# A change to a kernel

A Trainium2 kernel in raw Bass. Each change is traced through the code before it is run; then its result is given, and at the end why.

## The inputs

From the reference program:

~~~python
D_MODEL = 1024
BATCH = 1
SEQ = 256
DEPTH = 2
GRID_W = 64
CTX_LEN = 256
HEAD_DIM = 64
ATTN_SCALE = HEAD_DIM ** -0.5
BLOCK = 128
N_MIX_HEADS = D_MODEL // HEAD_DIM
A_HEADS = N_MIX_HEADS // 2
A_KV_HEADS = A_HEADS // 4
A_WINDOW = 128
B_HEADS = N_MIX_HEADS - A_HEADS
NA_KH_MAX = 8
NA_KW = 16
NA_QCOLS = 16
NA_KCOLS = 32
C_HEADS = D_MODEL // (2 * HEAD_DIM)
C_VDIM = 2 * HEAD_DIM
ROPE_THETA = 10000.0
ROPE_AXIS_DIM = HEAD_DIM // 2
FF_DIM = 256 * math.ceil(8 * D_MODEL / (3 * 256))
N_EXPERTS = 8
TOP_K = 2
EXPERT_FF = 7 * D_MODEL // 2
LN_EPS = 1e-5
N_EVEN = (DEPTH + 1) // 2
N_ODD = DEPTH // 2
DN_ALPHA = (2 * DEPTH) ** 0.25
DN_BETA = (8 * DEPTH) ** -0.25
MASK_VALUE = -1e30
A_Q = A_HEADS * HEAD_DIM
A_KV = A_KV_HEADS * HEAD_DIM
B_W = B_HEADS * HEAD_DIM
AB_SPLITS = [A_Q, A_Q + A_KV, A_Q + 2 * A_KV, A_Q + 2 * A_KV + B_W, A_Q + 2 * A_KV + 2 * B_W]
AB_IN = A_Q + 2 * A_KV + 3 * B_W
AB_OUT = A_Q + B_W
C_QK = C_HEADS * 2 * HEAD_DIM
~~~

The reference program's inputs, by name, type and shape:

~~~text
x: float32 [1, 256, 1024]
c: float32 [1, 1024]
ctx: float32 [1, 256, 1024]
c_ctx: float32 [1024]
w_mod: float32 [2, 1024, 6144]
b_mod: float32 [2, 6144]
ln_g: float32 [2, 2, 1024]
ln_b: float32 [2, 2, 1024]
w_in_ab: float32 [1, 1024, 2304]
w_out_ab: float32 [1, 1024, 1024]
sink_a: float32 [1, 8]
rpb_b: float32 [1, 8, 15, 31]
w_in_c: float32 [1, 1024, 3072]
w_out_c: float32 [1, 1024, 1024]
lam_c: float32 [1, 4, 64]
subln_c: float32 [1, 128]
w_ffn_up: float32 [1, 1024, 5632]
w_ffn_down: float32 [1, 2816, 1024]
w_router: float32 [1, 1024, 8]
w_exp_up: float32 [1, 8, 1024, 7168]
w_exp_down: float32 [1, 8, 3584, 1024]
~~~

## The kernel

This version passes the check below. Parts that the changes do not touch are left out, as marked.

~~~python
import math
from contextlib import ExitStack
import numpy as np
import concourse.bass as bass
from concourse import mybir
F32 = mybir.dt.float32
F32R = mybir.dt.float32r
U32 = mybir.dt.uint32
I32 = mybir.dt.int32
ALU = mybir.AluOpType
ACT = mybir.ActivationFunctionType
AX = mybir.AxisListType
P = 128
D = 1024
KT = D // P
SEQ = 256
CTX = 256
BLK = 4
TOK = BLK * P
DEPTH = 2
# ... lines 21 to 33 left out
NE = 8
# ... lines 35 to 38 left out
SCALE = HD ** -0.5
# ... lines 40 to 45 left out
LANE = 32
RING = 4
MRING = 7
# ... lines 49 to 51 left out
C_ID, C_ROT, C_MA, C_MB, C_COS, C_SIN, C_IOTA, C_ADD = 0, 128, 256, 768, 832, 1088, 1344, 1352
C_ALL = 1354
NS = 3
BIG = 2 * P
SLOTS = BIG + NS * LANE
PARTS = SEQ // LANE
NC = NE * PARTS
NI = 9
TC, TE = 8, 48
M_TRI, M_IOTA, M_I32, M_ONE, M_SUM = 0, 128, 384, 512, 640
M_THR, M_KEY, M_C, M_E, M_T0, M_KROW, M_3N, M_NI, M_SLOT = 672, 673, 674, 675, 676, 677, 685, 693, 702
CM_ALL = M_SLOT + NS * NI
# ... lines 64 to 95 left out
def item_constants():
# ... lines 97 to 101 left out
    cm[:, M_SUM:M_SUM + LANE] = np.tile(np.eye(LANE, dtype=np.float32), (P // LANE, 1))
# ... lines 103 to 116 left out
def trunk(nc, x, ctx_in, vecs, consts, item_consts, w_mod, ln_g, ln_b, w_in_ab, w_out_ab, sink_a, rpb, w_in_c,
          w_out_c, lam_c, subln, w_up, w_down, w_router, w_eup, w_edown, out):
    ctx = ExitStack()
    with ctx:
# ... lines 121 to 123 left out
        def sem(name):
            return ctx.enter_context(nc.semaphore(name))
        K = 1024
        X = sb("X", [P, BLK, D], F32, 0)
# ... lines 128 to 133 left out
        CN = sb("CN", [P, C_ALL], F32, 112 * K)
# ... lines 135 to 139 left out
        MODC = sb("MODC", [P, DEPTH, 48, 2], F32, o); o += 768
        SINK = sb("SINK", [P, A_HEADS], F32, o); o += 32
        LAMP = sb("LAMP", [P, 4 * HD], F32, o); o += 1024
        SUBC = sb("SUBC", [P, 1], F32, o); o += 32
        SM = sb("SM", [P, 384], F32, o); o += 1536
# ... lines 145 to 167 left out
        LNR = sb("LNR", [P, 2, D], F32, R0 + 72 * K)
        TMP = sb("TMP", [P, 512], F32, R0 + 80 * K)
# ... lines 170 to 181 stand in the diff
        big_at = [q for q, o in enumerate(order) if o[0] == "big"]
        small_at = [q for q, o in enumerate(order) if o[0] != "big"]
        assert CPI % MRING == 0 and len(big_at) == BPI and 2 * MOD_PRE % RING == 0
        FS = sb("FS", [P, KT, NS * LANE], F32, 0)
        SEL = sb("SEL", [P, 2, 640], F32, 3 * K)
# ... lines 187 to 189 left out
        FE = sb("FE", [P, KT, BIG], F32, 52 * K)
# ... lines 191 to 196 left out
        BACK = sb("BACK", [P, 5, 2 * P], F32, 112 * K + 512)
# ... lines 198 to 206 left out
        CM = sb("CM", [P, CM_ALL], F32, R0 + 60 * K)
        o = R0 + 60 * K + 4 * CM_ALL + (-4 * CM_ALL) % 32
        SR = sb("SR", [P, 368], F32, o); o += 4 * 368
        TAB = sb("TAB", [1, 96], I32, o); o += 4 * 96
        SST = sb("SST", [P, 3, 512], F32, o); o += 6144
        YA = sb("YA", [P, 2, 512], F32, o); o += 4096
        YS = sb("YS", [P, NS, 512], F32, o); o += 6144
# ... lines 214 to 219 left out
        SU = lambda g: SM[:, 32 + (g % 2) * 4:36 + (g % 2) * 4]
# ... lines 221 to 241 left out
        POS = SR[:, 144:288].rearrange("p (b c) -> p b c", b=2)
        KEYC, RANK, PRES0, PRES, NIT, IDXC = (SR[0:NC, 288 + i:289 + i] for i in range(6))
        KEYR, CMPR = SR[0:NC, 296:304], SR[0:NC, 304:312]
        CHOICE = SR[0:NC, 320:320 + (NS + 1) * NI]
        GW = SM[:, 224:240].rearrange("p (b e) -> p b e", b=2)
        PS = ctx.enter_context(nc.psum_tensor("PS", [P, 8, 512], F32))
# ... lines 248 to 262 left out
        for nh in range(2):
# ... lines 264 to 266 left out
        for st in range(FT // 2):
# ... lines 268 to 271 left out
        for nh, u, nk, k0 in units:
# ... lines 273 to 278 left out
        for nh in range(2):
# ... lines 280 to 282 left out
        for nh in range(2):
# ... lines 284 to 383 left out
        s_ix = sem("slot_numbers_in_psum")
        s_isel = sem("slot_choice_ready")
# ... lines 386 to 392 stand in the diff
        s_heh = sem("gathered_hi_ready")
        s_he = sem("gathered_split")
        s_bhi = sem("big_weights_hi_ready")
        s_blo = sem("big_weights_lo_ready")
        s_bused = sem("big_chunk_used")
# ... lines 398 to 404 left out
        s_sev = sem("small_sums_copied")
# ... lines 406 to 409 left out
        s_y = sem("expert_out_copied")
        s_gtp = sem("return_matrix_in_psum")
        s_gtc = sem("return_matrix_ready")
        s_sc2 = sem("scattered_in_psum")
        s_myd = sem("expert_out_added")
# ... lines 415 to 521 left out
        def chunk_used(q, i):
            if q < 0:
                q, ahead = q + CPI, 0
            else:
                ahead = 1
            if q in big_at:
                return s_blo, i * BPI + (ahead * BPI + big_at.index(q) + 1)
# ... lines 529 to 537 stand in the diff
            sp.dma_start(VRN[:, :], vecs[112:160, :]).then_inc(s_const, 16)
            sp.dma_start(CN[:, :], consts).then_inc(s_const, 16)
            def load_mod(m):
                l, nb, kh = m // N_MOD, m // 2 % NB_MOD, m % 2
                sp.dma_start(raw("mod", m), w_mod[l, nb, kh]).then_inc(landed("mod", m)[0], 16)
            for c in range(2 * MOD_PRE):
                if c >= RING:
                    sp.wait_ge(s_modused, c - RING + 1)
                load_mod(c)
            order_of = {v: k for k, v in pos.items()}
            for what, c in loads:
                before, cb = order_of[pos[what, c] - RING]
                sp.wait_ge(s_lo if before == "weight" else s_modused, cb + 1)
                if what == "mod":
                    load_mod(c)
                else:
# ... lines 554 to 572 stand in the diff
                sp.wait_ge(s_ln, ln_before[3] + b - 1)
                sp.dma_start(out[0, (b - 2) * P:(b - 1) * P, :], X[:, b, :]).then_inc(s_out, 16)
            sp.wait_ge(s_out, 32)
        @block.gpsimd
        def _(gp):
            gp.memset(ZP[:, :], 0.0).then_inc(s_zp, 1)
            gp.memset(ZERO[:, :], 0.0).then_inc(s_zero, 1)
            gp.memset(ST[:, :, 2:LANE], 0.0).then_inc(s_stz, 1)
# ... lines 581 to 603 left out
            for p in range(3):
                if p % 2 == 0:
                    gp.wait_ge(s_otr, 16 if p == 0 else 20)
                else:
                    gp.wait_ge(s_ln, ln_before[p])
                gp.dma_start(LNR[:, 0, :], ln_g[p // 2, p % 2].partition_broadcast(P)).then_inc(s_lnr, 16)
                gp.dma_start(LNR[:, 1, :], ln_b[p // 2, p % 2].partition_broadcast(P)).then_inc(s_lnr, 16)
                if p == 2:
                    gp.dma_start(CM[:, :], item_consts).then_inc(s_cm, 16)
                    gp.memset(WR[:, :, :], 0.0).then_inc(s_wz, 1)
# ... lines 614 to 622 stand in the diff
        def _(pe):
            mm = nc.tensor.matmul
            def mm3(ps, ah, al, bh, bl, start, stop):
                mm(ps, ah, bh, start=start, stop=False)
# ... lines 627 to 961 left out
            def router():
# ... lines 963 to 985 left out
                mm(PS[:, 2, 8:16], one, MASKS[:, 0, :], start=False, stop=True).then_inc(s_rk, 1)
                pe.wait_ge(s_pr, 1)
                mm(PS[0:NC, 3, 16:24], one[0:NC, 0:NC], CMPR, start=True, stop=True).then_inc(s_nd, 1)
                pe.wait_ge(s_pp, 1)
                mm(PS[0:NC, 3, 24:25], tri[0:NC, 0:NC], PRES, start=True, stop=True).then_inc(s_ix, 1)
                pe.wait_ge(s_isel, 1)
# ... lines 992 to 997 stand in the diff
                for b in range(2):
                    last = mm(PS[:, 7 if dt % 2 == 0 else 1, 0:SLOTS], X[:, 2 + b, dt * P:(dt + 1) * P],
                              SEL[:, b, 0:SLOTS], start=(b == 0), stop=(b == 1))
                last.then_inc(s_gat, 1)
            def scatter(b, bank):
                for n in range(2 + NS):
                    y = YA[:, n, :] if n < 2 else YS[:, n - 2, :]
                    last = mm(PS[:, bank, :], BACK[:, n, b * P:(b + 1) * P], y, start=(n == 0), stop=(n == 1 + NS))
                last.then_inc(s_sc2, 1)
            def experts():
# ... lines 1008 to 1017 stand in the diff
                            pe.wait_ge(s_he, i * 2 + (kh + 1))
                        if st >= 1 and kh == 0:
                            pe.wait_ge(s_bsil if what == "g" else s_bmul, i * (2 * NST) + 2 * st)
                        pe.wait_ge(s_blo, i * BPI + (BPI + a + 1))
# ... lines 1022 to 1028 left out
                        last.then_inc(s_bused, 1)
                    def small_up(st, j, what, kh):
                        n = 6 * st + 3 * (what == "u") + j
                        q = order.index((j, what, st, kh))
# ... lines 1033 to 1040 stand in the diff
                            last = mm(PS[k * LANE:(k + 1) * LANE, 4 + n % 2, :],
                                      FS[:, kh * 4 + k, j * LANE:(j + 1) * LANE], w[:, k, :],
                                      start=(kh == 0), stop=(kh == 1))
                        last.then_inc(s_sused, 1)
                    def small_turn(n):
                        pe.wait_ge(s_sev, i * (6 * NST) + (n + 1))
                        if n >= 1:
                            pe.wait_ge(s_sadd, i * (6 * NST) + n)
                        for ht in range(4):
                            last = nc.tensor.transpose(PS[:, 7, ht * P:(ht + 1) * P],
                                                       SST[:, n % 3, ht * P:(ht + 1) * P], ident)
                        last.then_inc(s_stp, 1)
                    def big_turn(st, s):
# ... lines 1054 to 1063 left out
                    def back_turn(part):
# ... lines 1065 to 1073 left out
                    def big_down(nh, st):
# ... lines 1075 to 1086 left out
                        last.then_inc(s_bused, 1)
                    def small_down(nh, st, j):
# ... lines 1089 to 1176 stand in the diff
                scatter(1, 7)
            h_phase(0)
# ... lines 1179 to 1191 left out
        def _(act):
            fn = nc.scalar.activation
# ... lines 1194 to 1212 left out
            def h_phase(h):
                l, seg = h // 2, 3 * (h % 2)
                act.wait_ge(s_modc, 1 if h == 0 else 3 + MOD_ATT)
                for dt in range(KT):
                    act.wait_ge(s_hps, h_before[h] + dt + 1)
                    for s, lo in ((1, 0), (0, CTX)):
                        if h == 3 and s == 1:
                            continue
                        last = fn(F[:, dt, lo:lo + 256], PS[:, dt % 4, lo:lo + 256], ACT.Identity,
                                  bias=MODC[:, l, seg * 8 + dt, s:s + 1],
                                  scale=MODC[:, l, (seg + 1) * 8 + dt, s:s + 1])
# ... lines 1224 to 1330 left out
            def norm_halves(p):
# ... lines 1332 to 1340 left out
                def modulate(half, dts):
                    for dt in dts:
                        act.wait_ge(s_hps, h_before[h] + half * KT + dt // 2 * 2 + 2)
                        bank, at = half_place(half, dt)
                        fn(F[:, dt, half * CTX:(half + 1) * CTX], PS[:, bank, at:at + CTX], ACT.Identity,
                           bias=MODC[:, l, seg * 8 + dt, 1 - half:2 - half],
                           scale=MODC[:, l, (seg + 1) * 8 + dt, 1 - half:2 - half]).then_inc(s_hf, 1)
# ... lines 1348 to 1420 left out
            def gathered(i, dt):
                act.wait_ge(s_gat, i * KT + (dt + 1))
                ps = PS[:, 7 if dt % 2 == 0 else 1, 0:SLOTS]
                shift, scale = MODC[:, 1, 24 + dt, 0:1], MODC[:, 1, 32 + dt, 0:1]
                fn(FE[:, dt, :], ps[:, 0:BIG], ACT.Identity, bias=shift, scale=scale)
                fn(FS[:, dt, :], ps[:, BIG:SLOTS], ACT.Identity, bias=shift, scale=scale).then_inc(s_gev, 1)
            def gathered_hi(i, kh):
# ... lines 1428 to 1452 stand in the diff
                    act.wait_ge(s_bused, i * BPI + (4 * st + 2))
                    if st >= 1:
                        act.wait_ge(s_bmul, i * (2 * NST) + 2 * st)
                    for s in range(2):
                        fn(MT[:, s, :], PS[:, s, :], ACT.Silu).then_inc(s_bsil, 1)
                def big_copy(st, s):
                    act.wait_ge(s_btp, i * (2 * NST) + (2 * st + s + 1))
                    fn(GA[:, 4 * st:4 * st + 4, s * P:(s + 1) * P],
                       PS[:, 6, :].rearrange("p (k q) -> p k q", k=4), ACT.Copy).then_inc(s_bga, 1)
                def big_product_hi(n):
                    st = n % NST
                    act.wait_ge(s_bused, i * BPI + (4 * NST + max(n - 1, 0)))
                    if n < NST:
                        act.wait_ge(s_bga, i * (2 * NST) + (2 * st + 2))
                    fn(TH[:, n % 2, :, :], GA[:, 4 * st:4 * st + 4, :], ACT.Copy).then_inc(s_th, 1)
                def small_copy(st, at):
                    n = 6 * st + at
                    act.wait_ge(*small_used(at % 3, "gu"[at // 3], st, 1, i))
                    if n >= 3:
                        act.wait_ge(s_stp, i * (6 * NST) + (n - 2))
                    fn(SST[:, n % 3, :], PS[:, 4 + n % 2, :], ACT.Copy).then_inc(s_sev, 1)
                def small_silu(st, j):
                    act.wait_ge(s_sadd, i * (6 * NST) + (6 * st + j + 1))
                    fn(SSIL[:, j, :], SSIL[:, j, :], ACT.Silu).then_inc(s_ssil, 1)
                def back_copy(part):
                    act.wait_ge(s_gtp, i * 3 + (part + 1))
# ... lines 1479 to 1536 stand in the diff
        def _(dve):
            v = nc.vector
# ... lines 1539 to 1585 left out
            def fold(l, seg, j):
                g, b = (VT[:, 112 + 8 * (2 * j + r):120 + 8 * (2 * j + r)].unsqueeze(2).to_broadcast([P, KT, 2])
                        for r in range(2))
                shift, scale = (MODC[:, l, 8 * (seg + r):8 * (seg + r + 1), :] for r in range(2))
# ... lines 1590 to 1625 left out
            def attention0():
# ... lines 1627 to 1629 left out
                def front(gi, b, g):
                    nk = n_keys(0, b)
                    two = b >= 2
                    for j in range(4):
# ... lines 1634 to 1638 left out
                        if two:
                            add = CN[:, C_MA + (b - 2) * SEQ:C_MA + (b - 1) * SEQ] if g < 2 else \
# ... lines 1641 to 1913 left out
            for t in range(PARTS // 2):
                v.scalar_tensor_tensor(pos[:, :, :, t], ranks, 1.0 - t * LANE, MASKS, ALU.add, ALU.mult)
            dve.wait_ge(s_nd, 1)
# ... lines 1917 to 1923 stand in the diff
            dve.wait_ge(s_ix, 1)
            link(v.tensor_copy(IDXC, PS[0:NC, 3, 24:25]))
            v.tensor_scalar(CHOICE[:, 0:NS * NI], CM[0:NC, M_SLOT:M_SLOT + NS * NI], IDXC, PRES,
                            ALU.is_equal, ALU.mult).then_inc(s_isel, 1)
            link(v.tensor_scalar(POS, POS, -1.0, None, ALU.add))
            dve.wait_ge(s_tb, 1)
            n = (NS + 1) * NI
            v.tensor_scalar(TAB[:, TC:TC + n], PS[0:1, 3, 32:32 + n], float(NC), None, ALU.add)
# ... lines 1932 to 1956 stand in the diff
                dve.wait_ge(s_heh, i * 2 + (kh + 1))
                half = slice(4 * kh, 4 * kh + 4)
                v.tensor_tensor(LE[:, half, :], FE[:, half, :], HE[:, half, :].bitcast(F32),
                                ALU.subtract).then_inc(s_he, 1)
            def add_back(part, bank, count):
                dve.wait_ge(s_sc2, count)
                v.tensor_tensor(ACC[part][:, :], ACC[part][:, :], PS[:, bank, :], ALU.add).then_inc(s_myd, 1)
# ... lines 1964 to 1966 left out
            link(v.tensor_scalar(SUD, EXD, 1.0, None, ALU.add))
            link(v.reciprocal(WTOP[:, :, 0], SUD))
# ... lines 1969 to 1979 stand in the diff
                                    ALU.subtract).then_inc(s_blo, 1)
                def big_product(st):
                    dve.wait_ge(s_bused, i * BPI + (4 * st + 4))
                    for s in range(2):
                        dve.wait_ge(s_bsil, i * (2 * NST) + (2 * st + s + 1))
                        if st >= 1:
                            dve.wait_ge(s_btp, i * (2 * NST) + (2 * (st - 1) + s + 1))
                        v.tensor_tensor(AF[:, s, :], MT[:, s, :], PS[:, 2 + s, :], ALU.mult).then_inc(s_bmul, 1)
                def big_product_lo(n):
                    st = n % NST
                    dve.wait_ge(s_th, i * (2 * NST) + (n + 1))
                    if n == 0:
                        dve.wait_ge(s_bmul, i * (2 * NST) + 2 * NST)
                    if n == 1:
                        dve.wait_ge(s_btp, i * (2 * NST) + 2 * NST)
                    v.tensor_tensor(TL[:, n % 2, :, :], GA[:, 4 * st:4 * st + 4, :], TH[:, n % 2, :, :].bitcast(F32),
                                    ALU.subtract).then_inc(s_tl, 1)
# ... lines 1997 to 2000 left out
                def small_gate(st, j):
                    if st >= 1:
                        dve.wait_ge(s_smul, i * (3 * NST) + (3 * (st - 1) + j + 1))
                    small_add(6 * st + j, SSIL[:, j, :].rearrange("p (k t) -> p k t", k=4))
                def small_product(st, j):
                    gs = GS[:, j, 4 * st:4 * st + 4, :]
                    small_add(6 * st + 3 + j, gs)
                    dve.wait_ge(s_ssil, i * (3 * NST) + (3 * st + j + 1))
# ... lines 2009 to 2058 stand in the diff
INPUTS = ["x", "ctx", "vecs", "consts", "item_consts", "w_mod", "ln_g", "ln_b", "w_in_ab", "w_out_ab", "sink_a", "rpb_b",
          "w_in_c", "w_out_c", "lam_c", "subln_c", "w_ffn_up", "w_ffn_down", "w_router", "w_exp_up", "w_exp_down"]
# ... lines 2061 to 2085 left out
~~~

## The check

Each version is built for the chip and then run in the instruction-level simulator with its race detector on. The run must end, and the outputs must be finite and agree with the reference within bounds. A version can fail by a data race, a semaphore race, a deadlock, NaN or inf, wrong values, a read of memory that it has not written, or a refusal by the build. The simulator fills memory that was never written with NaN and refuses most reads of bytes that still belong to an earlier tile.

## Change 1, to the kernel above

~~~diff
--- before.py
+++ after.py
@@ -170,12 +170,12 @@
         WR = sb("WR", [P, KT, LANE], F32, 113 * K)
         LSUM = sb("LSUM", [P, SEQ], F32, R0 + 48 * K)
         NST = EFT // 4
-        up_order = [("big", "g", 0), (0, "g", 0), (0, "g", 1), (1, "g", 0),
-                    ("big", "g", 1), (1, "g", 1), (2, "g", 0), (2, "g", 1),
-                    ("big", "u", 0), (0, "u", 0), (0, "u", 1), (1, "u", 0),
-                    ("big", "u", 1), (1, "u", 1), (2, "u", 0), (2, "u", 1)]
+        up_order = [(0, "g", 0), (0, "g", 1), (1, "g", 0), ("big", "g", 0),
+                    (1, "g", 1), (2, "g", 0), (2, "g", 1), ("big", "g", 1),
+                    (0, "u", 0), (0, "u", 1), (1, "u", 0), ("big", "u", 0),
+                    (1, "u", 1), (2, "u", 0), (2, "u", 1), ("big", "u", 1)]
         order = [(who, what, st, kh) for st in range(NST) for who, what, kh in up_order]
-        order += [(who, "d", st, nh) for nh in range(2) for st in range(NST) for who in ("big", 0, 1, 2)]
+        order += [(who, "d", st, nh) for nh in range(2) for st in range(NST) for who in (0, 1, "big", 2)]
         CPI = len(order)
         BPI = 6 * NST
         SPI = CPI - BPI
@@ -386,7 +386,10 @@
         s_tb = sem("slot_table_in_psum")
         s_tab = sem("slot_table_ready")
         s_ini = sem("expert_buffers_cleared")
-        s_sel = sem("token_selection_ready")
+        s_sel = sem("small_token_selection_ready")
+        s_selb = sem("big_token_selection_ready")
+        s_gsm = sem("small_gathered_in_psum")
+        s_gfs = sem("small_gathered_modulated")
         s_selg = sem("weighted_selection_ready")
         s_gat = sem("gathered_in_psum")
         s_gev = sem("gathered_modulated")
@@ -529,9 +532,9 @@
             return s_sused, i * SPI + (ahead * SPI + small_at.index(q) + 1)
         def small_used(who, what, st, h, i):
             return s_sused, i * SPI + (SPI + small_at.index(order.index((who, what, st, h))) + 1)
-        def count_load(eng):
+        def last_load(eng):
             eng.wait_ge(s_tab, 1)
-            return eng.value_load(TAB[0:1, 0:1], min_val=2, max_val=NE)
+            return eng.value_load(TAB[0:1, 0:1], min_val=1, max_val=NE - 1)
         @block.sync
         def _(sp):
             sp.dma_start(VR[:, :], vecs[0:112, :]).then_inc(s_const, 16)
@@ -554,19 +557,27 @@
                     kind, src = chunks[c]
                     sp.dma_start(kview(kind, raw(what, c)), src).then_inc(landed(what, c)[0], 16)
             sp.wait_ge(s_lo, C_MOE)
-            n_it = count_load(sp)
-            with sp.Fori(0, n_it) as i:
+            last_i = last_load(sp)
+            def load_experts(i, phase):
                 e = {}
                 for n, who in enumerate((0, 1, 2, "big")):
                     e[who] = sp.value_load(TAB[0:1, bass.ds(i + (TE + n * NI), 1)], min_val=0, max_val=NE - 1)
                 for q, (who, what, st, h) in enumerate(order):
+                    if (what == "d") != (phase == "down"):
+                        continue
                     sp.wait_ge(*chunk_used(q - MRING, i))
                     if what == "d":
                         src = w_edown[bass.ds(e[who], 1), h, st]
                     else:
                         src = w_eup[bass.ds(e[who], 1), int(what == "u"), st, h]
                     sp.dma_start(expert_raw(q), src.rearrange("e p n -> p (e n)")).then_inc(s_mland[q % MRING], 16)
-            sp.wait_ge(*chunk_used(-MRING, n_it))
+            load_experts(0, "up")
+            with sp.Fori(0, last_i) as i:
+                load_experts(i, "down")
+                load_experts(i + 1, "up")
+            load_experts(last_i, "down")
+            sp.wait_ge(*chunk_used(-1, last_i + 1))
+            sp.wait_ge(*chunk_used(-2, last_i + 1))
             sp.dma_start(LNR3[:, 0, :], ln_g[1, 1].partition_broadcast(P)).then_inc(s_lnr3, 16)
             sp.dma_start(LNR3[:, 1, :], ln_b[1, 1].partition_broadcast(P)).then_inc(s_lnr3, 16)
             for b in (2, 3):
@@ -614,9 +625,6 @@
                     gp.wait_ge(s_wz, 1)
                     gp.dma_start(WR[:, :, 0:NE], w_router[0].rearrange("(k p) e -> p k e", p=P)).then_inc(s_wr, 16)
             gp.wait_ge(s_sel, 1)
-            gp.memset(YA[:, :, :], 0.0).then_inc(s_ini, 1)
-            gp.memset(YS[:, :, :], 0.0).then_inc(s_ini, 1)
-            gp.memset(BACK[:, :, :], 0.0).then_inc(s_ini, 1)
             for part in range(4):
                 gp.memset(ACC[part][:, :], 0.0).then_inc(s_ini, 1)
         @block.tensor
@@ -992,6 +1000,18 @@
                 n = (NS + 1) * NI
                 mm(PS[0:1, 3, 32:32 + n], CM[0:NC, M_C:M_C + 1], CHOICE, start=True, stop=True)
                 mm(PS[0:1, 3, 72:72 + n], CM[0:NC, M_E:M_E + 1], CHOICE, start=True, stop=True).then_inc(s_tb, 1)
+            def gather_small(dt):
+                for b in range(2):
+                    last = mm(PS[:, 7 if dt < 4 else 6, dt % 4 * NS * LANE:(dt % 4 + 1) * NS * LANE],
+                              X[:, 2 + b, dt * P:(dt + 1) * P], SEL[:, b, BIG:SLOTS], start=(b == 0), stop=(b == 1))
+                if dt % 4 == 3:
+                    last.then_inc(s_gsm, 1)
+            def gather_big(dt):
+                for b in range(2):
+                    last = mm(PS[:, dt // 2, dt % 2 * BIG:(dt % 2 + 1) * BIG], X[:, 2 + b, dt * P:(dt + 1) * P],
+                              SEL[:, b, 0:BIG], start=(b == 0), stop=(b == 1))
+                if dt % 2 == 1:
+                    last.then_inc(s_gat, 2)
             def gather(i, dt):
                 if dt >= 2:
                     pe.wait_ge(s_gev, i * KT + (dt - 1))
@@ -1008,10 +1028,12 @@
                 pe.wait_ge(s_tab, 1)
                 pe.wait_ge(s_sel, 1)
                 for dt in range(KT):
-                    gather(0, dt)
-                pe.wait_ge(s_ini, 7)
-                n_it = count_load(pe)
-                with pe.Fori(0, n_it) as i:
+                    gather_small(dt)
+                pe.wait_ge(s_selb, 1)
+                for dt in range(KT):
+                    gather_big(dt)
+                def phases(i):
+                    first = isinstance(i, int)
                     def big_up(st, what, kh):
                         a = 4 * st + 2 * (what == "u") + kh
                         if st == 0 and what == "g":
@@ -1033,8 +1055,8 @@
                         if kh == 0:
                             if n >= 2:
                                 pe.wait_ge(s_sev, i * (6 * NST) + (n - 1))
-                            else:
-                                pe.wait_ge(s_y, i * 10 + (8 + j))
+                            elif not first:
+                                pe.wait_ge(s_y, i * 10 + (6 + j))
                         pe.wait_ge(*expert_landed(q, i))
                         w = kview("m", expert_raw(q))
                         for k in range(4):
@@ -1089,88 +1111,105 @@
                         q = order.index((j, "d", st, nh))
                         if nh == 0:
                             pe.wait_ge(s_smul, i * (3 * NST) + (3 * st + j + 1))
+                            if st == 0 and j < 2:
+                                pe.wait_ge(s_sev, i * (6 * NST) + (6 * NST - 1 + j))
                             if st == 0 and j == 2:
                                 pe.wait_ge(s_bga, i * (2 * NST) + 2 * NST)
                         elif st == 0:
-                            pe.wait_ge(s_y, i * 10 + (10 + 2 + j + 1))
+                            pe.wait_ge(s_y, i * 10 + 10 + (1, 2, 5)[j])
                         pe.wait_ge(*expert_landed(q, i))
                         w = kview("m", expert_raw(q))
                         for k in range(4):
                             last = mm(PS[k * LANE:(k + 1) * LANE, 4 + j, :], GS[:, j, st * 4 + k, :], w[:, k, :],
                                       start=(st == 0), stop=(st == NST - 1))
                         last.then_inc(s_sused, 1)
-                    pe.wait_ge(s_gev, i * KT + KT)
-                    for st in range(NST):
-                        n = 6 * st
-                        big_up(st, "g", 0)
-                        if st >= 1:
-                            small_turn(n - 1)
-                        if st == 1:
-                            pe.wait_ge(s_myd, i * 4 + 2)
-                        if st >= 1:
-                            big_turn(st - 1, 0)
-                        small_up(st, 0, "g", 0)
-                        small_up(st, 0, "g", 1)
-                        if st >= 1:
-                            big_turn(st - 1, 1)
-                        small_up(st, 1, "g", 0)
-                        big_up(st, "g", 1)
-                        small_turn(n)
-                        if st == 0:
-                            pe.wait_ge(s_y, i * 10 + 10)
-                            scatter(0, 6)
-                        if st == 1:
-                            back_turn(0)
-                        small_up(st, 1, "g", 1)
-                        small_up(st, 2, "g", 0)
-                        small_up(st, 2, "g", 1)
-                        small_turn(n + 1)
-                        big_up(st, "u", 0)
-                        small_turn(n + 2)
-                        if st == 0:
-                            pe.wait_ge(s_myd, i * 4 + 1)
-                            scatter(1, 6)
-                        if st == 1:
-                            back_turn(1)
-                        small_up(st, 0, "u", 0)
-                        small_up(st, 0, "u", 1)
-                        small_up(st, 1, "u", 0)
-                        big_up(st, "u", 1)
-                        small_turn(n + 3)
-                        if st == 1:
-                            back_turn(2)
-                        small_up(st, 1, "u", 1)
-                        small_up(st, 2, "u", 0)
-                        small_up(st, 2, "u", 1)
-                        small_turn(n + 4)
-                    for nh in range(2):
+                    def up():
+                        if first:
+                            pe.wait_ge(s_gfs, 2)
+                        else:
+                            pe.wait_ge(s_gev, i * KT + KT)
                         for st in range(NST):
-                            big_down(nh, st)
-                            if (nh, st) == (0, 0):
-                                small_turn(6 * NST - 1)
-                                big_turn(NST - 1, 0)
-                                big_turn(NST - 1, 1)
-                            if (nh, st) == (1, 1):
-                                pe.wait_ge(s_gtc, i * 3 + 3)
-                                pe.wait_ge(s_y, i * 10 + 15)
-                                scatter(0, 7)
-                            if (nh, st) == (1, 2):
-                                scatter(1, 0)
-                            if nh == 1 and 3 <= st < 6:
-                                if st == 3:
-                                    pe.wait_ge(s_sel, i + 2)
-                                    pe.wait_ge(s_myd, i * 4 + 4)
-                                gather(i + 1, 2 * (st - 3))
-                                gather(i + 1, 2 * (st - 3) + 1)
-                            small_down(nh, st, 0)
-                            if (nh, st) == (1, 5):
-                                gather(i + 1, 6)
-                            small_down(nh, st, 1)
-                            if (nh, st) == (1, 5):
-                                gather(i + 1, 7)
-                            small_down(nh, st, 2)
-                pe.wait_ge(s_gev, n_it * KT + KT)
-                pe.wait_ge(s_y, n_it * 10 + 10)
+                            n = 6 * st
+                            small_up(st, 0, "g", 0)
+                            small_up(st, 0, "g", 1)
+                            if st >= 1:
+                                small_turn(n - 1)
+                            small_up(st, 1, "g", 0)
+                            if st == 1 and first:
+                                pe.wait_ge(s_gev, KT)
+                            big_up(st, "g", 0)
+                            small_turn(n)
+                            if st == 1 and not first:
+                                pe.wait_ge(s_myd, i * 4)
+                            if st >= 1:
+                                big_turn(st - 1, 0)
+                            small_up(st, 1, "g", 1)
+                            if st >= 1:
+                                big_turn(st - 1, 1)
+                            small_up(st, 2, "g", 0)
+                            small_up(st, 2, "g", 1)
+                            big_up(st, "g", 1)
+                            small_turn(n + 1)
+                            if st == 0 and not first:
+                                pe.wait_ge(s_y, i * 10 + 10)
+                                scatter(0, 6)
+                            if st == 1:
+                                back_turn(0)
+                            small_up(st, 0, "u", 0)
+                            small_up(st, 0, "u", 1)
+                            small_turn(n + 2)
+                            small_up(st, 1, "u", 0)
+                            big_up(st, "u", 0)
+                            small_turn(n + 3)
+                            if st == 0 and not first:
+                                pe.wait_ge(s_myd, i * 4 - 1)
+                                scatter(1, 6)
+                            if st == 1:
+                                back_turn(1)
+                            small_up(st, 1, "u", 1)
+                            small_up(st, 2, "u", 0)
+                            small_up(st, 2, "u", 1)
+                            big_up(st, "u", 1)
+                            small_turn(n + 4)
+                            if st == 1:
+                                back_turn(2)
+                    def down(more):
+                        for nh in range(2):
+                            for st in range(NST):
+                                small_down(nh, st, 0)
+                                if (nh, st) == (1, 6) and more:
+                                    gather(i + 1, 7)
+                                small_down(nh, st, 1)
+                                if (nh, st) == (0, 0):
+                                    small_turn(6 * NST - 1)
+                                    big_turn(NST - 1, 0)
+                                big_down(nh, st)
+                                if (nh, st) == (0, 0):
+                                    big_turn(NST - 1, 1)
+                                if (nh, st) == (1, 1):
+                                    pe.wait_ge(s_gtc, i * 3 + 3)
+                                    pe.wait_ge(s_y, i * 10 + 15)
+                                    scatter(0, 7)
+                                if (nh, st) == (1, 2):
+                                    scatter(1, 0)
+                                if nh == 1 and 3 <= st < 6 and more:
+                                    if st == 3:
+                                        pe.wait_ge(s_sel, i + 2)
+                                        pe.wait_ge(s_selb, i + 2)
+                                        pe.wait_ge(s_myd, i * 4 + 2)
+                                    gather(i + 1, 2 * (st - 3))
+                                    gather(i + 1, 2 * (st - 3) + 1)
+                                small_down(nh, st, 2)
+                                if (nh, st) == (1, 5) and more:
+                                    gather(i + 1, 6)
+                    return up, down
+                last_i = last_load(pe)
+                phases(0)[0]()
+                with pe.Fori(0, last_i) as i:
+                    phases(i)[1](True)
+                    phases(i + 1)[0]()
+                phases(last_i)[1](False)
+                pe.wait_ge(s_y, last_i * 10 + 20)
                 gates(3)
                 pe.wait_ge(s_gate, 12)
                 scatter(0, 6)
@@ -1428,25 +1467,32 @@
                 act.wait_ge(s_gev, i * KT + 4 * (kh + 1))
                 half = slice(4 * kh, 4 * kh + 4)
                 fn(HE[:, half, :], FE[:, half, :], ACT.Copy).then_inc(s_heh, 1)
-            def out_big(nh, i):
-                act.wait_ge(s_bused, i * BPI + (4 * NST + (nh + 1) * NST))
-                for s in range(2):
-                    fn(YA[:, s, :], PS[:, 2 * nh + s, :], ACT.Copy).then_inc(s_y, 1)
-            def out_small(nh, i):
-                for j in range(NS):
+            def out_one(j, nh, i):
+                if j == "big":
+                    act.wait_ge(s_bused, i * BPI + (4 * NST + (nh + 1) * NST))
+                    for s in range(2):
+                        fn(YA[:, s, :], PS[:, 2 * nh + s, :], ACT.Copy).then_inc(s_y, 1)
+                else:
                     act.wait_ge(*small_used(j, "d", NST - 1, nh, i))
                     fn(YS[:, j, :], PS[:, 4 + j, :], ACT.Copy).then_inc(s_y, 1)
             act.wait_ge(s_tab, 1)
             for dt in range(KT):
-                gathered(0, dt)
+                act.wait_ge(s_gsm, dt // 4 + 1)
+                last = fn(FS[:, dt, :], PS[:, 7 if dt < 4 else 6, dt % 4 * NS * LANE:(dt % 4 + 1) * NS * LANE],
+                          ACT.Identity, bias=MODC[:, 1, 24 + dt, 0:1], scale=MODC[:, 1, 32 + dt, 0:1])
+                if dt % 4 == 3:
+                    last.then_inc(s_gfs, 1)
+            for dt in range(KT):
+                act.wait_ge(s_gat, dt // 2 * 2 + 2)
+                fn(FE[:, dt, :], PS[:, dt // 2, dt % 2 * BIG:(dt % 2 + 1) * BIG], ACT.Identity,
+                   bias=MODC[:, 1, 24 + dt, 0:1], scale=MODC[:, 1, 32 + dt, 0:1]).then_inc(s_gev, 1)
                 if dt % 4 == 3:
                     gathered_hi(0, dt // 4)
-            act.wait_ge(s_ini, 7)
-            n_it = count_load(act)
-            with act.Fori(0, n_it) as i:
+            last_i = last_load(act)
+            def phases(i):
                 def big_hi(a):
                     act.wait_ge(*expert_landed(big_at[a], i))
-                    if a >= 2:
+                    if a >= 2 or not isinstance(i, int):
                         act.wait_ge(s_bused, i * BPI + (a - 1))
                     fn(BH[:, a % 2, :], expert_raw(big_at[a]), ACT.Copy).then_inc(s_bhi, 1)
                 def big_silu(st):
@@ -1479,58 +1525,72 @@
                     n = 2 if part < 2 else 1
                     fn(BACK[:, 2 * part:2 * part + n, :],
                        PS[:, 6, 0:n * 2 * P].rearrange("p (n q) -> p n q", n=n), ACT.Copy).then_inc(s_gtc, 1)
-                big_hi(0)
-                for st in range(NST):
-                    big_hi(4 * st + 1)
-                    if st >= 1:
-                        big_copy(st - 1, 0)
-                    small_copy(st, 0)
-                    if st >= 1:
-                        big_copy(st - 1, 1)
-                    big_hi(4 * st + 2)
-                    big_silu(st)
-                    small_silu(st, 0)
-                    if st == 1:
-                        back_copy(0)
-                    small_copy(st, 1)
-                    small_copy(st, 2)
-                    small_silu(st, 1)
-                    big_hi(4 * st + 3)
-                    small_silu(st, 2)
-                    if st == 1:
-                        back_copy(1)
-                    small_copy(st, 3)
-                    big_hi(4 * st + 4)
-                    if st == 1:
-                        back_copy(2)
-                    small_copy(st, 4)
-                    small_copy(st, 5)
-                big_product_hi(0)
-                for nh in range(2):
+                def up():
+                    if isinstance(i, int):
+                        big_hi(0)
                     for st in range(NST):
-                        n = nh * NST + st
-                        if (nh, st) == (1, 0):
-                            out_big(0, i)
-                            out_small(0, i)
-                        if n + 1 < 2 * NST:
-                            big_hi(4 * NST + n + 1)
-                        if n == 0:
-                            big_copy(NST - 1, 0)
-                            big_copy(NST - 1, 1)
-                        if n + 1 < 2 * NST:
-                            big_product_hi(n + 1)
-                        if nh == 1 and 3 <= st < 6:
-                            gathered(i + 1, 2 * (st - 3))
-                            gathered(i + 1, 2 * (st - 3) + 1)
-                        if (nh, st) == (1, 5):
-                            gathered(i + 1, 6)
-                            gathered(i + 1, 7)
-                act.wait_ge(s_bused, i * BPI + (BPI - 1))
-                gathered_hi(i + 1, 0)
-                act.wait_ge(s_bused, i * BPI + BPI)
-                gathered_hi(i + 1, 1)
-                out_big(1, i)
-                out_small(1, i)
+                        small_copy(st, 0)
+                        big_hi(4 * st + 1)
+                        if st >= 1:
+                            big_copy(st - 1, 0)
+                            big_copy(st - 1, 1)
+                        small_silu(st, 0)
+                        small_copy(st, 1)
+                        small_copy(st, 2)
+                        big_hi(4 * st + 2)
+                        big_silu(st)
+                        small_silu(st, 1)
+                        if st == 1:
+                            back_copy(0)
+                        small_copy(st, 3)
+                        small_silu(st, 2)
+                        big_hi(4 * st + 3)
+                        if st == 1:
+                            back_copy(1)
+                        small_copy(st, 4)
+                        small_copy(st, 5)
+                        big_hi(4 * st + 4)
+                        if st == 1:
+                            back_copy(2)
+                    big_product_hi(0)
+                    big_copy(NST - 1, 0)
+                def down(more):
+                    for nh in range(2):
+                        for st in range(NST):
+                            n = nh * NST + st
+                            if (nh, st) == (1, 0):
+                                out_one(0, 0, i)
+                                out_one(1, 0, i)
+                                out_one("big", 0, i)
+                                out_one(2, 0, i)
+                            if n + 1 < 2 * NST:
+                                big_hi(4 * NST + n + 1)
+                            if n == 0:
+                                big_copy(NST - 1, 1)
+                            if n + 1 < 2 * NST:
+                                big_product_hi(n + 1)
+                            if nh == 1 and 3 <= st < 6 and more:
+                                gathered(i + 1, 2 * (st - 3))
+                                gathered(i + 1, 2 * (st - 3) + 1)
+                            if (nh, st) == (1, 5) and more:
+                                gathered(i + 1, 6)
+                                gathered(i + 1, 7)
+                    out_one(0, 1, i)
+                    out_one(1, 1, i)
+                    if more:
+                        act.wait_ge(s_bused, i * BPI + (BPI - 1))
+                        gathered_hi(i + 1, 0)
+                        phases(i + 1)[2](0)
+                        act.wait_ge(s_bused, i * BPI + BPI)
+                        gathered_hi(i + 1, 1)
+                    out_one("big", 1, i)
+                    out_one(2, 1, i)
+                return up, down, big_hi
+            phases(0)[0]()
+            with act.Fori(0, last_i) as i:
+                phases(i)[1](True)
+                phases(i + 1)[0]()
+            phases(last_i)[1](False)
             gates(3)
             norm(3)
         @block.vector
@@ -1917,7 +1977,7 @@
             link(v.tensor_tensor(KEYR, PS[0:NC, 3, 16:24], CM[0:NC, M_3N:M_3N + NE], ALU.is_gt))
             link(v.reduce_sum(NIT, KEYR, AX.X))
             v.tensor_scalar(PRES, RANK, NIT, PRES0, ALU.is_ge, ALU.mult).then_inc(s_pp, 1)
-            v.tensor_copy(TAB[:, 0:1], NIT[0:1, :])
+            v.tensor_scalar(TAB[:, 0:1], NIT[0:1, :], -1.0, None, ALU.add)
             for t in range(PARTS // 2, PARTS):
                 last = v.scalar_tensor_tensor(pos[:, :, :, t], ranks, 1.0 - t * LANE, MASKS, ALU.add, ALU.mult)
             link(last)
@@ -1932,25 +1992,30 @@
             v.tensor_copy(TAB[:, TE:TE + n], PS[0:1, 3, 72:72 + n]).then_inc(s_tab, 1)
             def slot_loads(i, base, top):
                 return [dve.value_load(TAB[0:1, bass.ds(i + (base + n * NI), 1)], min_val=0, max_val=top)
-                        for n in (3, 0, 1, 2)]
-            def select(i):
+                        for n in (0, 1, 2, 3)]
+            def select(i, ready=None):
                 c = slot_loads(i, TC, NC)
+                if ready is not None:
+                    dve.wait_ge(s_gtp, ready)
                 for b in range(2):
-                    v.tensor_scalar(SEL[:, b, 0:BIG], CM[:, M_IOTA:M_IOTA + BIG], POS[:, b, bass.ds(c[0], 1)], None,
-                                    ALU.is_equal)
                     for j in range(NS):
                         last = v.tensor_scalar(SEL[:, b, BIG + j * LANE:BIG + (j + 1) * LANE],
-                                               CM[:, M_IOTA:M_IOTA + LANE], POS[:, b, bass.ds(c[1 + j], 1)], None,
+                                               CM[:, M_IOTA:M_IOTA + LANE], POS[:, b, bass.ds(c[j], 1)], None,
                                                ALU.is_equal)
                 last.then_inc(s_sel, 1)
+                for b in range(2):
+                    last = v.tensor_scalar(SEL[:, b, 0:BIG], CM[:, M_IOTA:M_IOTA + BIG], POS[:, b, bass.ds(c[3], 1)],
+                                           None, ALU.is_equal)
+                last.then_inc(s_selb, 1)
             def select_weighted(i):
                 c, e = slot_loads(i, TC, NC), slot_loads(i, TE, NE - 1)
+                dve.wait_ge(s_gat, i * KT + KT)
                 for b in range(2):
-                    v.tensor_scalar(SEL[:, b, 0:BIG], CM[:, M_IOTA:M_IOTA + BIG], POS[:, b, bass.ds(c[0], 1)],
-                                    GW[:, b, bass.ds(e[0], 1)], ALU.is_equal, ALU.mult)
+                    v.tensor_scalar(SEL[:, b, 0:BIG], CM[:, M_IOTA:M_IOTA + BIG], POS[:, b, bass.ds(c[3], 1)],
+                                    GW[:, b, bass.ds(e[3], 1)], ALU.is_equal, ALU.mult)
                     for j in range(NS):
                         last = v.tensor_scalar(SEL[:, b, BIG + j * P:BIG + (j + 1) * P], CM[:, M_I32:M_I32 + P],
-                                               POS[:, b, bass.ds(c[1 + j], 1)], GW[:, b, bass.ds(e[1 + j], 1)],
+                                               POS[:, b, bass.ds(c[j], 1)], GW[:, b, bass.ds(e[j], 1)],
                                                ALU.is_equal, ALU.mult)
                 last.then_inc(s_selg, 1)
             def gathered_lo(i, kh):
@@ -1969,11 +2034,12 @@
             link(v.tensor_tensor(WTOP[:, :, 1], EXD, WTOP[:, :, 0], ALU.mult))
             link(v.tensor_tensor(OHW, OH, WTOP.unsqueeze(3).to_broadcast([P, 2, 2, NE]), ALU.mult))
             link(v.tensor_tensor(GW, OHW[:, :, 0, :], OHW[:, :, 1, :], ALU.add))
-            dve.wait_ge(s_ini, 7)
+            dve.wait_ge(s_ini, 4)
             gathered_lo(0, 0)
             gathered_lo(0, 1)
-            n_it = count_load(dve)
-            with dve.Fori(0, n_it) as i:
+            last_i = last_load(dve)
+            def phases(i):
+                first = isinstance(i, int)
                 def big_lo(a):
                     dve.wait_ge(s_bhi, i * BPI + (a + 1))
                     v.tensor_tensor(BL[:, a % 2, :], expert_raw(big_at[a]), BH[:, a % 2, :].bitcast(F32),
@@ -2009,50 +2075,57 @@
                     dve.wait_ge(s_sadd, i * (6 * NST) + (6 * st + 3 + j + 1))
                     v.tensor_tensor(gs, gs, SSIL[:, j, :].rearrange("p (k t) -> p k t", k=4),
                                     ALU.mult).then_inc(s_smul, 1)
-                big_lo(0)
-                for st in range(NST):
-                    big_lo(4 * st + 1)
-                    if st >= 1:
-                        small_product(st - 1, 2)
-                    big_lo(4 * st + 2)
-                    small_gate(st, 0)
-                    if st == 0:
-                        add_back(1, 6, i * 4 + 1)
-                    small_gate(st, 1)
-                    big_lo(4 * st + 3)
-                    small_gate(st, 2)
-                    if st == 0:
-                        add_back(3, 6, i * 4 + 2)
-                    small_product(st, 0)
-                    big_lo(4 * st + 4)
-                    big_product(st)
-                    if st == 0:
-                        dve.wait_ge(s_gat, i * KT + KT)
-                        select_weighted(i)
-                    small_product(st, 1)
-                big_product_lo(0)
-                for nh in range(2):
+                def up():
+                    if first:
+                        big_lo(0)
                     for st in range(NST):
-                        n = nh * NST + st
-                        if n + 1 < 2 * NST:
-                            big_lo(4 * NST + n + 1)
-                        if n == 0:
-                            small_product(NST - 1, 2)
-                        if n + 1 < 2 * NST:
-                            big_product_lo(n + 1)
-                        if (nh, st) == (1, 0):
-                            dve.wait_ge(s_gtp, i * 3 + 3)
-                            select(i + 1)
-                        if (nh, st) == (1, 1):
-                            add_back(0, 7, i * 4 + 3)
-                        if (nh, st) == (1, 2):
-                            add_back(2, 0, i * 4 + 4)
-                gathered_lo(i + 1, 0)
-                gathered_lo(i + 1, 1)
+                        if st >= 1:
+                            small_product(st - 1, 2)
+                        big_lo(4 * st + 1)
+                        small_gate(st, 0)
+                        big_lo(4 * st + 2)
+                        small_gate(st, 1)
+                        if st == 0 and not first:
+                            add_back(1, 6, i * 4 - 1)
+                        small_gate(st, 2)
+                        big_lo(4 * st + 3)
+                        small_product(st, 0)
+                        if st == 0 and not first:
+                            add_back(3, 6, i * 4)
+                        big_lo(4 * st + 4)
+                        big_product(st)
+                        small_product(st, 1)
+                        if st == 0:
+                            select_weighted(i)
+                    big_product_lo(0)
+                    small_product(NST - 1, 2)
+                def down(more):
+                    for nh in range(2):
+                        for st in range(NST):
+                            n = nh * NST + st
+                            if n + 1 < 2 * NST:
+                                big_lo(4 * NST + n + 1)
+                                big_product_lo(n + 1)
+                            if (nh, st) == (1, 0) and more:
+                                select(i + 1, i * 3 + 3)
+                            if (nh, st) == (1, 1):
+                                add_back(0, 7, i * 4 + 1)
+                            if (nh, st) == (1, 2):
+                                add_back(2, 0, i * 4 + 2)
+                    if more:
+                        gathered_lo(i + 1, 0)
+                        phases(i + 1)[2](0)
+                        gathered_lo(i + 1, 1)
+                return up, down, big_lo
+            phases(0)[0]()
+            with dve.Fori(0, last_i) as i:
+                phases(i)[1](True)
+                phases(i + 1)[0]()
+            phases(last_i)[1](False)
             chain_sem[0], chain[0], term[0] = s_dve2, 0, 0
-            add_back(1, 6, n_it * 4 + 1)
-            add_back(3, 7, n_it * 4 + 2)
-            dve.wait_ge(s_myd, n_it * 4 + 2)
+            add_back(1, 6, last_i * 4 + 3)
+            add_back(3, 7, last_i * 4 + 4)
+            dve.wait_ge(s_myd, last_i * 4 + 4)
             residual(3, 0)
             residual(3, 1)
             norm(3)
~~~

### Trace

1. Diff inventory.
- `up_order`, `order`: smalls first, `big` fourth; the down order is 0, 1, big, 2.
- Semaphores: `s_selb`, `s_gsm`, `s_gfs` added.
- `last_load`: TAB[0] now bounds 1..7.
- SP: `load_experts(i, phase)`, with up(0), a loop of down(i) and up(i+1), then down(last). The final waits become `chunk_used(-1)` and `chunk_used(-2)`.
- Pool: memsets of YA, YS, BACK dropped.
- PE: `gather_small` (banks 7, 6), `gather_big` (banks 0-3), rotated phases, new s_y and s_myd arithmetic.
- ACT: `out_one` order 0, 1, big, big, 2; first gather evacuated to FS, then FE; next `big_hi(0)` moved into down.
- DVE: TAB[0] = NIT-1, `select` split, `select_weighted` moved, add_back counts shifted.

2. Order sizes. FT is 3584/128 = 28, so NST = 7. The up part is 16·7 = 112 chunks and the down part 8·7 = 56, so CPI = 168, BPI = 42 and SPI = 126. 168 % 7 = 0, and `len(big_at) == BPI` holds. Chunks 164..167 are 0, 1, big, 2. Hence `chunk_used(-1)` is s_sused at its end and `chunk_used(-2)` is s_blo at its end, which is 42 + (last+1)·42 with the base of 42 that PE's `i * BPI + (BPI + a + 1)` implies. The LNR3 load therefore follows every raw use.

3. Do the loops agree on trips? With n_it = 2, TAB[0] = 1: up(0), one trip (down 0, up 1), down(1). SP, PE, ACT and DVE all have that shape, and SP's load sequence is still 0..167 per item, so ring slots and landing counts continue. With n_it = 8, i+1 reaches 7, inside NI = 9. NIT is read after its `link`.

4. s_y. The old waits imply a base of 10 whose producer is not printed; the only removed line that increments s_y is the YA copy in `out_big`, which `out_one` has again. Item i-1's nh = 1 outputs land at i·10+6 (j=0), +7 (j=1), +8, +9 (big) and +10 (j=2). `i * 10 + (6 + j)` guards banks 4 and 5 exactly. In nh = 1, `(1, 2, 5)[j]` matches the order 0, 1, big, big, 2. The last wait, last·10+20, is the full total.

5. s_sc2 and s_myd. Item 0 has no scatter in up; its down gives 1, 2. Up(1) uses `i * 4 - 1` = 3 and `i * 4` = 4, and down(1) gives 5, 6. With last = 1 the tail asks 7 and 8, which match. PE waits for s_myd 3 before reusing bank 6 and 4 before `big_turn(0, 0)`.

6. First gather. Small blocks are 96 columns, four in a bank ending at 384. Big blocks are 256, two filling 512. Each start/stop pair finishes before the next start in that bank. By the Trainium skill's PSUM page a start clears flags, not data, so earlier finished columns survive. ACT waits s_gsm 1 or 2, and s_gat 2, 4, 6, 8 from the four increments of 2; both are after the whole bank is written. FS is complete at s_gfs 2, which PE awaits before `small_up`. `big_up` g0 waits s_he 1, which follows evacuation of banks 0 and 1; g1 waits s_he 2, which follows banks 2 and 3 and precedes the u half.

7. Does DVE overwrite SEL too early? `select_weighted(0)` waits s_gat 8, and small gathers precede big ones on PE. `select(i+1)` waits s_gtp i·3+3, after the back transposes. PE waits for both s_sel and s_selb at i+2. Slot indices now run n = 0, 1, 2, 3 with big as c[3], as SP's enumeration has it.

8. Removed clears. Are YA, YS or BACK read unwritten? The up scatters are under `not first`. The earliest scatter is at (1, 1) of item 0, after s_gtc 3 and s_y 15, so BACK's three parts, both YA halves and three YS rows exist. Four ACC clears remain, and DVE waits 4.

9. Up trip st = 3, looking for a cycle. n = 18. PE: small 0 needs s_sev 17, turn 17 needs s_sev 18 and s_sadd 17, small 1 needs s_sev 18; all come from trip 2. `big_up` a = 12 needs BL 12, made at the end of trip 2. ACT copies 18, then does `big_hi(13)` (chunk 55, whose slot needs chunk 48, just used). Turn 18 feeds gate 0, then silu 0, copies 19 and 20, `big_hi(14)` (slot of chunk 52, small 1 g1, which copy 19 already needs). Gate 2 needs turn 20, issued after small 0 u. `big_hi(15)` follows copy 21, and `big_hi(16)` needs chunk 60 used, which copy 22 needs too. No wait points forward.

10. The same at st = 0 of item 1: `add_back(1, 6)` sits before gate 2, and PE's `scatter(0, 6)` is before turn 2. It waits for s_y 20, which ACT reaches before its next up. `add_back(3, 6)` comes after product 0, and its scatter follows turn 3. At st = 1 `back_turn(0..2)` and `back_copy(0..2)` interleave in order. The waits inside `big_turn` and `back_turn` are left out.

11. Up to down. ACT ends with `big_product_hi(0)`, then `big_copy(6, 0)`. PE does small_down 0 (s_sev 41), 1 (s_sev 42), turn 41, `big_turn(6, 0)`, `big_down`, `big_turn(6, 1)`, small_down 2 (s_bga 14). `big_hi(29)` needs chunk 118, whose slot held chunk 111, already split. DVE does product_lo(0) before small_product(6, 2), and its s_th comes without that product. It closes without a cycle.

12. Down to the next up. `big_hi(0)` waits (i+1)·42-1, so `big_down` index 40, the last reader of BH[0] and BL[0], is done. Chunk 3 of the next item needs chunk 164, PE's first of st 6. `big_hi(1)` waits (i+1)·42, freeing parity 1. DVE's lo order matches ACT's hi order. Gather 6 needs s_gev 5 and gather 7 needs 6; ACT reaches them at st 5 after `big_hi(41)`, which waits s_bused 40, met at st 4.

13. Last item. `if ... more` drops PE's `s_myd, i * 4 + 2`. Can final `scatter(1, 7)` or `gates(3)` hit bank 7 while `add_back(0, 7)` reads it? DVE issues `add_back(0, 7)` at st 1 and `add_back(2, 0)` at st 2, both before later `big_lo` calls. PE's last `big_down` consumes values that DVE made at st 5, and the s_y wait needs that matmul through ACT. The Trainium skill's TensorE page calls DVE strict FIFO, so both reads precede. Bank 6 is evacuated by the final s_y count.

14. Engine rules: ACT and DVE are the only PSUM readers; new outputs are at most 512 columns. SP gains several register loads per trip, with no printed limit.

15. Weighing: no count or bank mismatch was found. The riskiest new access is final `scatter(1, 7)` without a direct s_myd wait; it is closed by `pe.wait_ge(s_y, last_i * 10 + 20)` together with DVE order ahead of the last `big_lo`. Residual risk lies in unprinted waits and register use. The forecast is a pass.

Verdict before the run: it passes the check (chance of passing: 80 in 100).

### Result

The version passed the check.

## Why change 1 passed

A near version deadlocked:

~~~text
DeadlockException: Deadlock detected!
simulate(): machine quiescent with 16 timeline(s) still parked — deadlock:
  Core 0: ACT waits for PE, PE waits for ACT.
  The program has branches, so an instruction said to be still to come may never run.
  Core 0: ACT is stuck at I-14351 (Activation, kernel.py:1464): gathered_in_psum (Sem196) is 12 and must be >= 13. PE I-10053 (Matmult, kernel.py:1019) adds 1 on each pass of its loop, and PE is stuck in that loop at I-10128; 7 more instructions would add to it.
[cut]
~~~

From that version to this one:

~~~diff
--- before.py
+++ after.py
@@ -1178,6 +1178,6 @@
                             for st in range(NST):
                                 small_down(nh, st, 0)
-                                if (nh, st) == (1, 5) and more:
-                                    gather(i + 1, 6)
+                                if (nh, st) == (1, 6) and more:
+                                    gather(i + 1, 7)
                                 small_down(nh, st, 1)
                                 if (nh, st) == (0, 0):
@@ -1202,5 +1202,5 @@
                                 small_down(nh, st, 2)
                                 if (nh, st) == (1, 5) and more:
-                                    gather(i + 1, 7)
+                                    gather(i + 1, 6)
                     return up, down
                 last_i = last_load(pe)
~~~

PE's item-to-item gather could most easily break. `gather` waits `pe.wait_ge(s_gev, i * KT + (dt - 1))`, so block 6 may start only once ACT has modulated block 4. PE must therefore issue block 4 first, and this rule comes from the code.

In `down(more)`, blocks 4 and 5 are issued at `(1, 5)` after `big_down`. Block 6 follows `small_down(nh, st, 2)` there, and block 7 waits for `if (nh, st) == (1, 6) and more:`. ACT runs `gathered` in the order 4, 5, 6, 7 at its own `(1, 5)`, behind waits for 40 big chunks used, all from PE's `(1, 4)` or earlier.

The near version put `gather(i + 1, 6)` right after `small_down(nh, st, 0)` at `(1, 5)`, ahead of blocks 4 and 5. Its message fits: s_gat was 12, which is 8 from item 0 plus blocks 0 to 3 of item 1, and ACT wanted 13, block 4. PE, likely in block 6's wait for s_gev 8 + 5 = 13, could not reach block 4, so each waited for the other. The two differing placements of `gather` are what removes the cycle.

The trace in hindsight. Step 12 comes closest. It recounts correctly that block 6 needs s_gev 5 and block 7 needs 6 within the item, and that ACT reaches them after s_bused 40. It never sets down that PE issues blocks 4 and 5 before 6, the order the near version broke, so that risk was closed only in part; step 15 ranked another access highest.

Step 2 is false: "FT is 3584/128 = 28". The code has `NST = EFT // 4`; 28 is EFT, and NST = 7 stands.

Steps 4, 10 and 14 leaned on unprinted lines: the s_y base of 10, the waits in `big_turn` and `back_turn`, and register limits. The pass settles these for the simulated check, not for a chip.

To carry over. When gather blocks are moved among other work in a software-pipelined kernel, list the issuing engine's order block by block and check that each wait on an earlier block's evacuation comes after that block's own issue.
